# A change to a kernel

A Trainium2 kernel in Tile. Each change is traced through the code before it is run; then its result is given, and at the end why.

## The inputs

From the reference program:

~~~python
D_MODEL = 1024
BATCH = 1
SEQ = 512
DEPTH = 2
CHUNK = 64
EPS = 1e-6
CONV_CH = D_MODEL // 2
CONV_WIDTH = 31
GLA_HEADS = 4
GLA_DK = D_MODEL // 16
GLA_DV = D_MODEL // 8
GLA_GATE_RANK = 16
GLA_GATE_TAU = 16.0
FOX_HEADS = 16
FOX_HD = D_MODEL // FOX_HEADS
Q_BLOCK = 128
PEER_HEADS = 8
PEER_NKEYS = 128
PEER_N = PEER_NKEYS * PEER_NKEYS
PEER_QDIM = 256
PEER_TOPK = 16
PEER_TOKEN_BLOCK = 128
EVEN_IN = 2 * CONV_CH + 2 * GLA_HEADS * GLA_DK + 2 * GLA_HEADS * GLA_DV + GLA_GATE_RANK
ODD_IN = 3 * FOX_HEADS * FOX_HD + FOX_HEADS
kernel_name = 'hybrid_conv_gla_fox_peer_trunk'
_drawn_inputs = setup_inputs
def setup_inputs(seed: int = 0) -> dict:
    key = jax.random.key(seed)
    ks = iter(jax.random.split(key, 32))
    n_even = (DEPTH + 1) // 2
    n_odd = DEPTH // 2
    f32 = jnp.float32
    D = D_MODEL
    def nrm(shape, scale):
        return jax.random.normal(next(ks), shape, f32) * scale
    def gain(shape):
        return 1.0 + 0.05 * jax.random.normal(next(ks), shape, f32)
    return {
        'x': nrm((BATCH, SEQ, D), 1.0),
        'ev_norm_mix': gain((n_even, D)),
        'ev_w_in': nrm((n_even, D, EVEN_IN), D ** -0.5),
        'ev_conv_w': nrm((n_even, CONV_WIDTH, CONV_CH), CONV_WIDTH ** -0.5),
        'ev_conv_b': nrm((n_even, CONV_CH), 0.02),
        'ev_conv_ln_g': gain((n_even, CONV_CH)),
        'ev_conv_ln_b': nrm((n_even, CONV_CH), 0.02),
        'ev_gate_w2': nrm((n_even, GLA_GATE_RANK, GLA_HEADS * GLA_DK), GLA_GATE_RANK ** -0.5),
        'ev_gate_b': nrm((n_even, GLA_HEADS * GLA_DK), 0.1),
        'ev_gla_norm_g': gain((n_even, GLA_DV)),
        'ev_w_out': nrm((n_even, CONV_CH + GLA_HEADS * GLA_DV, D), (CONV_CH + GLA_HEADS * GLA_DV) ** -0.5),
        'od_norm_mix': gain((n_odd, D)),
        'od_w_in': nrm((n_odd, D, ODD_IN), D ** -0.5),
        'od_fgate_b': jax.random.uniform(next(ks), (n_odd, FOX_HEADS), f32, minval=1.0, maxval=4.0),
        'od_q_norm_g': gain((n_odd, FOX_HD)),
        'od_k_norm_g': gain((n_odd, FOX_HD)),
        'od_w_out': nrm((n_odd, FOX_HEADS * FOX_HD, D), (FOX_HEADS * FOX_HD) ** -0.5),
        'ffn_norm': gain((DEPTH, D)),
        'peer_wq': nrm((DEPTH, D, PEER_HEADS * PEER_QDIM), D ** -0.5),
        'peer_keys': nrm((DEPTH, PEER_HEADS, 2, PEER_NKEYS, PEER_QDIM // 2), (PEER_QDIM // 2) ** -0.5),
        'peer_u': nrm((DEPTH, PEER_N, D), D ** -0.5),
        'peer_v': nrm((DEPTH, PEER_N, D), (PEER_HEADS * PEER_TOPK) ** -0.5),
    }
def setup_inputs(seed=0):
    import zlib
    import numpy as np
    out = dict(_drawn_inputs(seed))
    spreads = {}
    factors = {'ev_conv_b': 2.751,
     'ev_conv_ln_b': 5.342,
     'ev_gate_b': 3.252,
     'od_q_norm_g': 5.149,
     'od_k_norm_g': 5.409,
     'ffn_norm': 4.326}
    for name, (base, spread) in spreads.items():
        noise = np.random.default_rng([zlib.crc32(name.encode()), seed]).standard_normal(out[name].shape)
        drawn = base * np.exp(spread * noise) if base else spread * noise
        out[name] = jnp.asarray(drawn.astype(out[name].dtype))
    for name, factor in factors.items():
        out[name] = (out[name] * factor).astype(out[name].dtype)
    return out
~~~

## The kernel

This version passes the check below. Parts that the changes do not touch are left out, as marked.

~~~python
import concourse.bass as bass
import concourse.tile as tile
from concourse import mybir
F32 = mybir.dt.float32
F32R = mybir.dt.float32r
BF16 = mybir.dt.bfloat16
I32 = mybir.dt.int32
U32 = mybir.dt.uint32
U8 = mybir.dt.uint8
AF = mybir.ActivationFunctionType
ALU = mybir.AluOpType
AX = mybir.AxisListType
PSUM = bass.MemoryType.PSUM
DRAM = bass.MemoryType.DRAM
P = 128
D = 1024
T = 512
NB = T // P
KD = D // P
EPS = 1e-6
NE1 = 128
SLOTS = 128
HEADS = 8
TOPK = 16
DB = (1, 2, 3)
BLOCKS = (1, 2, 3, 0)
TD = len(DB) * P
TG = 16
NTG = TD // TG
EC = 8
KEEP = 24
ROWS = 5
LAG = 2
AHEAD = 4
WQU = 4
PLAIN = 4
QTAIL = 3
TAIL = 12
SETTLE = 7
NEG = -3.0e38
TILE = {"schedule_with_timeline_sim": True}
class Trunk:
    def __init__(self, tc, A, out):
        self.tc, self.nc, self.A, self.out = tc, tc.nc, A, out
    def split(self, raw, hi, lo, eng=None):
        first = self.nc.scalar.activation(hi, raw, AF.Copy)
        self.last_lo = (eng or self.nc.vector).tensor_tensor(lo, raw, hi.bitcast(F32), op=ALU.subtract)
        return first
    def raw(self, src):
        raw = self.ws.tile([P, D], F32, tag="raw", name="raw", bufs=4)
        self.last_raw = self.nc.sync.dma_start(raw, src)
        return raw
    def weight(self, src, shape=None, eng=None, after=None):
        nc = self.nc
        raw = self.early.pop(0) if self.early else self.raw(src)
        hi = self.ws.tile([P, D], F32R, tag="whi", name="whi", bufs=3)
        lo = self.ws.tile([P, D], F32R, tag="wlo", name="wlo", bufs=3)
        if after:
            with self.tc.issue_after(after.ins):
                self.last_hi = self.split(raw, hi, lo, eng)
        else:
            self.last_hi = self.split(raw, hi, lo, eng)
        if shape:
            a, b = shape
            hi = hi.rearrange("p (a b) -> p a b", a=a)
            lo = lo.rearrange("p (a b) -> p a b", a=a)
        return hi, lo
    def bank(self, shape=None, name="bank"):
        return self.ps.tile(shape or [P, 512], F32, tag="a", name=name, bufs=6)
    def mm3(self, out, lh, ll, rh, rl, first, last):
        mm = self.nc.tensor.matmul
        mm(out, lh, rh, start=first, stop=False)
        mm(out, lh, rl, start=False, stop=False)
        return mm(out, ll, rh, start=False, stop=last)
    def load_gain(self, i):
        self.grow = self.np.tile([P, D], F32, name="grow", bufs=1)
        self.nc.sync.dma_start(self.grow, self.A["gains"][i:i + 1].to_broadcast([P, D]))
    def norm(self, i, blocks=3):
        nc = self.nc
        pool = self.tc.tile_pool(name=f"rms{i}", bufs=1, side="right", reuse_waits="tile")
        rp = pool.__enter__()
        xs = {}
        def scale(b, dst=None):
            ss = self.np.tile([P, 1], F32, name="ss", bufs=NB)
            rs = self.np.tile([P, 1], F32, name="rs", bufs=NB)
            xs[b] = rp.tile([P, D], F32, name="xs", bufs=blocks) if dst is None else dst
            self.last_sq = nc.scalar.activation(xs[b], self.xb[b], AF.Square, accum_out=ss)
            nc.vector.tensor_scalar(ss, ss, 1.0 / D, EPS, op0=ALU.mult, op1=ALU.add)
            nc.gpsimd.tensor_tensor(rs, ss, self.mhalf, op=ALU.pow)
            nc.vector.scalar_tensor_tensor(xs[b], self.xb[b], rs, self.grow, op0=ALU.mult, op1=ALU.mult)
        def flip(b, hT):
            for c in range(2):
                p = self.bank([P, 4, P])
                for k in range(4):
                    kk = (4 * c + k) * P
                    mm = nc.tensor.transpose(p[:, k], xs[b][:, kk:kk + P], self.ident)
                hi, lo = [h[:, 4 * c:4 * c + 4, b * P:(b + 1) * P] for h in hT]
                nc.scalar.activation(hi, p, AF.Copy)
                nc.vector.tensor_tensor(lo, p, hi.bitcast(F32), op=ALU.subtract)
            return mm
        def close():
            pool.__exit__(None, None, None)
            if i + 1 < 4:
                self.load_gain(i + 1)
        return scale, flip, close
    def keep(self):
        self.kept = self.dp.tile([len(DB), P, D], F32, name="kept")
    def chain(self):
        last = []
        def run(f, *args):
            if last:
                with self.tc.issue_after(last.pop().ins):
                    last.append(f(*args))
            else:
                last.append(f(*args))
            return last[0]
        return run
    def new_hT(self):
        hi = self.hp.tile([P, KD, T], F32R, tag="hhi", name="hhi")
        lo = self.hp.tile([P, KD, T], F32R, tag="hlo", name="hlo")
        return hi, lo
    def proj_T(self, src, hT, eng=None, between=None, after=None):
        wh, wl = self.weight(src, (KD, P), eng, after)
        p = self.bank()
        for k in range(KD):
            self.mm3(p, wh[:, k], wl[:, k], hT[0][:, k], hT[1][:, k], k == 0, k == KD - 1)
            if between and k % 2:
                between()
        return p
    def rows(self, hT):
        return [[h[:, k] for k in range(KD)] for h in hT]
    def proj_nat(self, srcs, hT, lead=0, order=range(4), done=None, between=None, eng=None):
        start, rest = self.nat_parts(srcs, hT, lead, order, done, between, eng)
        for b in range(NB if lead else 0):
            start(b)
        return rest()
    def nat_parts(self, srcs, hT, lead=0, order=range(4), done=None, between=None, eng=None):
        acc = [self.bank() for _ in range(NB)]
        def load(kps):
            return [(kp, *self.weight(srcs[kp], (2, 512), eng)) for kp in kps]
        def sweep(ws, blocks):
            for kp, wh, wl in ws:
                for a in range(2):
                    k = 2 * kp + a
                    for b in blocks:
                        s = slice(b * P, (b + 1) * P)
                        mm = self.mm3(acc[b], hT[0][k][:, s], hT[1][k][:, s], wh[:, a], wl[:, a],
                                      kp == order[0] and a == 0, kp == order[-1] and a == 1)
            return mm
        first = load(order[:lead])
        def rest():
            end = 1 if done else 4
            for kp in order[lead:end]:
                sweep(load([kp]), range(NB))
                if between:
                    between()
            if done:
                ws = load(order[end:])
                done([lambda b, w=w: sweep([w], [b]) for w in ws], acc)
            return acc
        return lambda b: sweep(first, [b]), rest
    def small_weight(self, sp, src, n, name):
        nc = self.nc
        raw = sp.tile([P, KD, n], F32, name=name + "r")
        nc.sync.dma_start(raw, src)
        hi = sp.tile([P, KD, n], F32R, name=name + "h")
        lo = sp.tile([P, KD, n], F32R, name=name + "l")
        self.split(raw, hi, lo)
        return hi, lo
    def out_proj(self, w, yT, i, order=range(4), hT=None, between=None, middle=None):
        nc = self.nc
        def add(c, b, acc):
            xa = self.xb[b][:, c * 512:(c + 1) * 512]
            nc.vector.tensor_tensor(xa, xa, acc, op=ALU.add)
        def ends(sweeps, acc):
            run = self.chain()
            def finish(b):
                add(1, b, acc[b])
                if b:
                    nc.sync.dma_start(self.kept[b - 1], self.xb[b])
                    scale(b)
            for b in DB:
                for f in sweeps:
                    run(f, b)
                finish(b)
            for n, f in enumerate(sweeps):
                if hT and n == 0:
                    run(flip, 1, hT)
                    run(flip, 2, hT)
                if hT and n == 2:
                    run(flip, 3, hT)
                run(f, 0)
            finish(0)
            self.run = run
        for b, acc in enumerate(self.proj_nat(w[0], yT, order=order, between=between)):
            add(0, b, acc)
        if middle:
            middle()
        self.keep()
        self.next_norm = scale, flip, _ = self.norm(i)
        self.proj_nat(w[1], yT, order=order, done=ends)
    def log_sigmoid(self, sp, z, shape, dst):
        nc = self.nc
        e = sp.tile(shape, F32, name="ls_e", tag="t2", bufs=self.t2)
        u = sp.tile(shape, F32, name="ls_u", tag="t2", bufs=self.t2)
        nc.scalar.activation(e, z, AF.Abs)
        nc.scalar.activation(e, e, AF.Exp, scale=-1.0)
        nc.vector.tensor_scalar(u, e, 1.0, None, op0=ALU.add)
        nc.vector.tensor_scalar(dst, z, 0.0, None, op0=ALU.min)
        l = sp.tile(shape, F32, name="ls_l", tag="t2", bufs=self.t2)
# ... lines 211 to 213 left out
        nc.vector.tensor_tensor(dst, dst, u, op=ALU.add)
    def rsqrt(self, dst, src):
        nc = self.nc
        nc.scalar.activation(dst, src, AF.Ln, bias=self.epsc)
        self.last_exp = nc.scalar.activation(dst, dst, AF.Exp, scale=-0.5)
    def mix_even(self):
        nc, tc, A = self.nc, self.tc, self.A
        hT = self.new_hT()
        self.grow = self.np.tile([P, D], F32, name="grow", bufs=1)
        with tc.tile_pool(name="gain", bufs=1, side="right", reuse_waits="tile") as gp:
            g = gp.tile([1, D], F32, name="g")
            row = gp.tile([1, P], F32, name="row")
# ... lines 226 to 234 left out
        with tc.tile_pool(name="m0c", bufs=1) as sc:
# ... lines 236 to 242 left out
    def mix_even_body(self, hT, sc):
        nc, tc, A = self.nc, self.tc, self.A
        self.t2 = 5
        with tc.tile_pool(name="m0", bufs=1) as sp, tc.tile_pool(name="m0b", bufs=2) as sb:
            cw = sc.tile([P, 4, 31], F32, name="cw")
            nc.sync.dma_start(cw, A["conv_w"])
            ch = sc.tile([P, 3, 4], F32, name="ch")
            nc.sync.dma_start(ch, A["conv_c"])
            gw2 = sc.tile([17, 256], F32, name="gw2")
            nc.sync.dma_start(gw2, A["gate_w"])
            glg = sc.tile([P, 1], F32, name="glg")
            nc.sync.dma_start(glg, A["gla_g"])
            masks = sc.tile([P, 7, T // 2], U8, name="masks")
            wi = A["w_in0"]
            qT = sp.tile([P, 2, T], F32, name="qT")
            kT = sp.tile([P, 2, T], F32, name="kT")
            v = sp.tile([P, NB, 512], F32, name="v")
            la = sp.tile([P, NB, 256], F32, name="la")
            bT = sp.tile([P, 2, T], F32, name="bT")
            upad = sp.tile([P, 4, 30 + T], F32, name="upad")
            y = sp.tile([P, 4, T], F32, name="y")
            sr = sp.tile([P, 4, T], F32, name="sr")
            qe = sp.tile([P, 2, T], F32, name="qe")
            kd = sp.tile([P, 2, T], F32, name="kd")
            eb = sp.tile([P, 2, NB], F32, name="eb")
            kn = sp.tile([P, 2, 3, P], F32, name="kn")
            st = sp.tile([P, 2, 3, P], F32, name="st")
            at = sp.tile([P, 4, NB, P], F32, name="at")
# ... lines 271 to 273 left out
            def pump(n):
                for _ in range(min(n, len(later))):
                    later.pop(0)()
            PEFROM = (31, 31, 20, 0)
            conv = {}
            def taps(i, j0, j1):
                for j in range(j0, j1):
                    u, w = upad[:, i, j:j + T], cw[:, i, j:j + 1]
                    if j >= PEFROM[i]:
                        if j == PEFROM[i]:
                            conv[i] = self.ps.tile([P, T], F32, tag="b", name="pc", bufs=2)
                        dg = sb.tile([P, P], F32, name="dg", bufs=3)
# ... lines 286 to 295 left out
            def glu(i, mid=None):
                pv = self.proj_T(wi[i], hT, nc.gpsimd if i == 0 else None)
                if mid:
                    mid()
                pg2 = self.proj_T(wi[4 + i], hT)
                sg = sb.tile([P, T], F32, name="sg", tag="t2", bufs=self.t2)
                with tc.issue_after(self.last_ln.ins):
                    self.last_sigmoid = nc.scalar.activation(sg, pg2, AF.Sigmoid)
                nc.vector.tensor_tensor(upad[:, i, 30:], pv, sg, op=ALU.mult)
                for j in range(0, 31, 4):
                    later.append(lambda j=j: taps(i, j, min(j + 4, 31)))
            def ends(i):
                f = sb.tile([P, T], F32, name="f", tag="t2", bufs=self.t2)
                nc.scalar.activation(f, bT[:, i], AF.Exp)
                nc.vector.tensor_copy(eb[:, i], f.rearrange("p (b t) -> p b t", b=NB)[:, :, P - 1])
                nc.gpsimd.tensor_tensor(qe[:, i], qT[:, i], f, op=ALU.mult)
                f2 = sb.tile([P, NB, P], F32, name="f", tag="t2", bufs=self.t2)
                nc.gpsimd.tensor_tensor(f2, b4[:, i, :, P - 1:P].to_broadcast([P, NB, P]), b4[:, i], op=ALU.subtract)
                nc.scalar.activation(f2, f2, AF.Exp)
                nc.gpsimd.tensor_tensor(kd[:, i], kT[:, i], f2.rearrange("p b t -> p (b t)"), op=ALU.mult)
# ... lines 316 to 330 left out
            def diagonal(i):
                p = [self.bank([P, NB, P]) for h in range(2)]
                for b in range(NB):
                    t = slice(b * P, (b + 1) * P)
                    for h in range(2):
                        s = slice(h * 64, (h + 1) * 64)
                        nc.tensor.matmul(p[h][:, b], kT[s, i, t], qT[s, i, t], start=True, stop=True)
                for h in range(2):
                    nc.vector.tensor_tensor(at[:, 2 * i + h], p[h], self.ident[:, None, :].to_broadcast([P, NB, P]),
                                            op=ALU.mult)
            def factors(i, l):
# ... lines 342 to 344 left out
                f = sb.tile([P, T], F32, name="f", tag="t2", bufs=self.t2)
# ... lines 346 to 350 left out
                kf = sb.tile([P, T], F32, name="kf", bufs=3)
                qf = sb.tile([P, T // 2], F32, name="qf", bufs=3)
# ... lines 353 to 356 left out
            def level(i, l):
# ... lines 358 to 360 left out
                if l >= 0:
# ... lines 362 to 370 left out
                    for h in range(2):
                        dst = at[:, 2 * i + h].rearrange("p b t -> p (b t)")
                        dst = dst.rearrange("p (n h m) -> p n h m", h=2, m=m)[:, :, 1]
                        nc.vector.copy_predicated(dst, mk, p[h].rearrange("p (n m) -> p n m", m=m))
            def values(lead=0):
                acc = self.proj_nat(A["w_v0"][0], self.rows(hT), lead, between=lambda: both(1))
                for b in range(NB):
                    nc.scalar.activation(v[:, b], acc[b], AF.Copy)
            gh, gl = self.small_weight(sc, A["w_glr"], 16, "wg")
            glrT = sp.tile([17, T], F32, name="glrT")
            first = nc.vector.memset(glrT, 1.0)
            def gate():
                pg = self.bank([16, 512])
                for k in range(KD):
                    self.mm3(pg, gh[:, k], gl[:, k], hT[0][:, k], hT[1][:, k], k == 0, k == KD - 1)
                nc.vector.tensor_copy(glrT[0:16], pg)
            def exp_set():
                with tc.issue_after(self.last_sigmoid.ins):
                    nc.scalar.preload_act_table_set("natural_log_exp_and_others")
            def decays():
                exp_set()
                for hb in range(2):
                    pz = self.bank([P, 2, 256])
                    for bb in range(2):
                        b = 2 * hb + bb
                        nc.tensor.matmul(pz[:, bb], glrT[:, b * P:(b + 1) * P], gw2, start=True, stop=True)
                    self.log_sigmoid(sb, pz, [P, 2, 256], la[:, 2 * hb:2 * hb + 2])
            def sums(i):
                p = self.bank()
                for b in range(NB):
                    nc.tensor.matmul(p[:, b * P:(b + 1) * P], la[:, b, i * P:(i + 1) * P], self.tri[:, 0:P],
                                     start=True, stop=True)
                nc.scalar.activation(bT[:, i], p, AF.Copy, scale=1.0 / 16.0)
            def qk(i):
                p = self.proj_T(wi[8 + i], hT)
                nc.scalar.activation(qT[:, i], p, AF.Copy, scale=0.125)
                pump(1)
                p = self.proj_T(wi[10 + i], hT)
                nc.scalar.activation(kT[:, i], p, AF.Copy)
                pump(1)
            def load_masks():
                for l in range(7):
                    mf = sb.tile([P, T // 2], F32, name="mf", tag="t2", bufs=self.t2)
                    nc.sync.dma_start(mf, A["masks"][:, l])
                    nc.gpsimd.tensor_copy(masks[:, l], mf)
# ... lines 416 to 436 left out
            def both(n):
                for _ in range(n):
                    if gla:
                        gla.pop(0)()
                    pump(1)
            def gates(i):
                p = self.proj_T(wi[12 + i], hT, between=lambda: both(1))
                nc.scalar.activation(sr[:, i], p, AF.Copy)
                e = sb.tile([P, T], F32, name="sg", tag="t2", bufs=self.t2)
                nc.scalar.activation(e, p, AF.Exp, scale=-1.0)
                nc.scalar.activation(e, e, AF.Ln, bias=1.0)
                nc.scalar.activation(e, e, AF.Exp, scale=-1.0)
                nc.vector.tensor_tensor(sr[:, i], sr[:, i], e, op=ALU.mult)
# ... lines 450 to 457 left out
            def attend(hd):
# ... lines 459 to 467 left out
                sq = sb.tile([P, T], F32, name="sq", tag="t2", bufs=self.t2)
                nc.scalar.activation(sq, po, AF.Square)
                return po, sq
            def finish(hd, p, sq):
                pn = self.ps.tile([P, T], F32, tag="b", name="pn", bufs=2)
                nc.tensor.matmul(pn, self.o128, sq, start=True, stop=True)
                rs = sb.tile([P, T], F32, name="rs", tag="t2", bufs=self.t2)
                self.rsqrt(rs, pn)
                nc.vector.tensor_tensor(rs, p, rs, op=ALU.mult)
                nc.vector.scalar_tensor_tensor(sr[:, hd], rs, glg, sr[:, hd], op0=ALU.mult, op1=ALU.mult)
                return self.split(sr[:, hd], yb[0][:, 4 + hd], yb[1][:, 4 + hd])
            def centre():
                pm = self.bank()
                for i in range(4):
                    nc.tensor.matmul(pm, self.o512, y[:, i], start=(i == 0), stop=(i == 3))
                for i in range(4):
                    nc.vector.tensor_tensor(y[:, i], y[:, i], pm, op=ALU.subtract)
            def scale():
                pq = self.bank()
                for i in range(4):
                    sq = sb.tile([P, T], F32, name="sq", tag="t2", bufs=self.t2)
                    nc.scalar.activation(sq, y[:, i], AF.Square)
                    nc.tensor.matmul(pq, self.o512, sq, start=(i == 0), stop=(i == 3))
                rs = sb.tile([P, T], F32, name="rs", tag="t2", bufs=self.t2)
                self.rsqrt(rs, pq)
                for i in range(4):
                    e = nc.gpsimd if i % 2 else nc.vector
                    e.tensor_tensor(y[:, i], y[:, i], rs, op=ALU.mult)
            centre()
            both(len(gla))
            yb = self.new_hT()
            scale()
            a0 = attend(0)
            a1 = attend(1)
# ... lines 502 to 506 left out
            last = finish(3, *a3)
            with tc.issue_after(last.ins):
                for i in range(4):
                    nc.scalar.activation(y[:, i], y[:, i], AF.Silu, scale=ch[:, 1, i:i + 1], bias=ch[:, 2, i:i + 1])
                    self.split(y[:, i], yb[0][:, i], yb[1][:, i])
            self.out_proj(A["w_out0"], self.rows(yb), 1, (2, 3, 0, 1))
            self.hT = None
    def mix_odd(self):
        nc, tc, A = self.nc, self.tc, self.A
        with tc.issue_after(self.last_gelu.ins), tc.issue_after(self.last_act.ins):
            nc.scalar.preload_act_table_set("natural_log_exp_and_others")
        hT = self.new_hT()
        with tc.tile_pool(name="m1c", bufs=1) as sc:
            start, rest = self.nat_parts(A["w_v1"][0], self.rows(hT), 2, eng=nc.gpsimd)
            scale, flip, close = self.norm(2)
            for b in range(NB):
                scale(b)
                flip(b, hT)
                start(b)
            close()
            self.mix_odd_body(hT, sc, rest)
    def mix_odd_body(self, hT, sc, rest):
        nc, tc, A = self.nc, self.tc, self.A
        self.t2 = 4
        with tc.tile_pool(name="m1", bufs=1) as sp:
            pool = tc.tile_pool(name="m1b", bufs=2)
            sb = pool.__enter__()
            qkg = sc.tile([P, 2], F32, name="qkg")
            nc.sync.dma_start(qkg, A["qk_g"])
            nc.vector.tensor_scalar(qkg[:, 0:1], qkg[:, 0:1], 0.125, None, op0=ALU.mult)
            fb = sc.tile([16, 1], F32, name="fb")
            nc.sync.dma_start(fb, A["fgate_b"])
            nmask = sc.tile([P, P], BF16, name="nmask")
            nmf = sc.tile([P, P], F32, name="nmf")
            nc.sync.dma_start(nmf, A["negmask"])
            nc.vector.tensor_copy(nmask, nmf)
            idb = sc.tile([P, P], BF16, name="idb")
            nc.vector.tensor_copy(idb, self.ident)
            v = sp.tile([P, NB, D], F32, name="v")
            def vproj(c, acc):
                for b in range(NB):
                    nc.scalar.activation(v[:, b, c * 512:(c + 1) * 512], acc[b], AF.Copy)
# ... lines 549 to 553 left out
            fz = sb.tile([16, T], F32, name="fz", tag="t2", bufs=self.t2)
            nc.vector.tensor_scalar(fz, pf, fb, None, op0=ALU.add)
            self.log_sigmoid(sb, fz, [16, T], fz)
            lfn = sp.tile([P, NB, 16], F32, name="lfn")
            cT = sp.tile([16, 2, T], F32, name="cT")
            def sums_in():
                pl = self.bank([P, NB, 16])
                for b in range(NB):
                    nc.tensor.transpose(pl[:, b], fz[:, b * P:(b + 1) * P], self.ident[0:16, 0:16])
                nc.vector.tensor_copy(lfn, pl)
            def sums_out():
                pc = self.bank([16, T])
                for b in range(NB):
                    nc.tensor.matmul(pc[:, b * P:], lfn[:, b], self.tri[:, 0:T - b * P], start=(b == 0),
                                     stop=(b == NB - 1), skip_group_check=True)
                nc.vector.tensor_copy(cT[:, 0], pc)
                nc.vector.tensor_scalar(cT[:, 1], pc, -1.0, None, op0=ALU.mult)
            wi = A["w_in1"]
            oT = sp.tile([P, KD, T], F32R, name="ohi"), sp.tile([P, KD, T], F32R, name="olo")
            aug, PT, po = {}, {}, {}
            qk = [[sp.tile([66, 2, T], F32, name=f"{x}a{j}") for j in range(2)] for x in "qk"]
# ... lines 575 to 578 left out
            def project(hp, w, between=None):
                p = self.proj_T(wi[8 * w + hp], hT, between=between)
                sq = sb.tile([P, T], F32, name="sq", tag="t2", bufs=self.t2)
                nc.scalar.activation(sq, p, AF.Square)
                squares[hp, w] = p, sq
            def normalise(hp, w):
# ... lines 585 to 587 left out
                rs = sb.tile([P, T], F32, name="rs", tag="t2", bufs=self.t2)
# ... lines 589 to 597 left out
            def logits(u):
# ... lines 599 to 604 left out
                nm = sb.tile([P, 1], F32, name="nm", bufs=4)
                nc.vector.tensor_reduce(nm, pS[:, 0:n], axis=AX.X, op=ALU.max, negate=True)
                e = sb.tile([P, T], F32, name="pr", bufs=4)
                den = sb.tile([P, 1], F32, name="den", bufs=4)
# ... lines 609 to 612 left out
            def flip(u):
                hp, h, i = u
                if i == 0:
                    PT[hp, h] = sb.tile([P, NB, T], F32, name="PT")
                n = (i + 1) * P
                e = pr.pop(u)
                pT = self.bank([P, NB, P])
                for kb in range(i + 1):
                    nc.tensor.transpose(pT[:, kb], e[:, kb * P:(kb + 1) * P], self.ident)
                dst = PT[hp, h][:, 0:i + 1, i * P:n]
                if i == 3:
                    nc.scalar.activation(dst, pT[:, 0:i + 1], AF.Copy)
                else:
                    nc.vector.tensor_copy(dst, pT[:, 0:i + 1])
            def values(hp, h):
                if h == 0:
                    po[hp] = self.ps.tile([P, T], F32, tag="b", name="po", bufs=2)
                pt = PT.pop((hp, h))
                hd = 2 * hp + h
                for kb in range(NB):
                    nc.tensor.matmul(po[hp][h * 64:(h + 1) * 64, kb * P:], v[:, kb, hd * 64:(hd + 1) * 64],
                                     pt[:, kb, kb * P:], start=(kb == 0), stop=(kb == NB - 1), skip_group_check=True)
                if h == 1:
                    p = po.pop(hp)
                    nc.scalar.activation(oT[0][:, hp], p, AF.Copy)
                    nc.vector.tensor_tensor(oT[1][:, hp], p, oT[0][:, hp].bitcast(F32), op=ALU.subtract)
            units = [(hp, h, i) for hp in range(8) for h in range(2) for i in range(NB)]
            AHEAD = 3
            at = iter(range(len(units) + AHEAD + 1))
            def unit():
                n = next(at, None)
                if n is None:
                    return
                if n < len(units):
                    logits(units[n])
                if 0 <= n - AHEAD < len(units):
                    flip(units[n - AHEAD])
                if n - AHEAD - 1 >= 0 and units[n - AHEAD - 1][2] == NB - 1:
                    values(*units[n - AHEAD - 1][:2])
# ... lines 652 to 665 left out
    def open_x(self):
        self.xp = self.tc.tile_pool(name=f"x{self.nx}", bufs=1, side="right")
        self.nx += 1
        x = self.xp.__enter__().tile([P, NB - 1, D], F32, name="x")
        self.xb = [self.x0] + [x[:, b] for b in range(NB - 1)]
    def close_x(self):
        self.xp.__exit__(None, None, None)
    def peer(self, L):
        nc, tc, A = self.nc, self.tc, self.A
        with tc.tile_pool(name=f"ph{L}", bufs=1) as hp0:
            h0 = hp0.tile([P, D], F32, name="h0")
# ... lines 677 to 687 left out
            def last():
                self.run(flip, 0, hT)
                close()
                self.close_x()
            with tc.tile_pool(name=f"pe{L}", bufs=1) as sp, tc.tile_pool(name=f"pb{L}", bufs=2) as sb:
                self.peer_body(L, hT, h0, last, sp, sb)
    def topk(self, sb, s, n, v, i):
        nc = self.nc
        nc.vector.max(v[:, 0:8], s)
        nc.vector.max_index(i[:, 0:8], v[:, 0:8], s)
        t = sb.tile([P, n], F32, name="tk", tag=f"tk{n}")
        nc.vector.match_replace(t, v[:, 0:8], s, NEG)
        nc.vector.max(v[:, 8:16], t)
        nc.vector.max_index(i[:, 8:16], v[:, 8:16], t)
    def route(self, sb, s, E, SC, hd):
        nc = self.nc
        n = NB
        v1 = sb.tile([P, n, 2, TOPK], F32, name="v1")
        i1 = sb.tile([P, n, 2, TOPK], U32, name="i1")
# ... lines 707 to 709 left out
        cand = sb.tile([P, n, 64], F32, name="cand")
# ... lines 711 to 715 left out
        j = sb.tile([P, n, TOPK], U32, name="j")
        for b in range(n):
            self.topk(sb, cand[:, b], 64, SC[:, b, hd], j[:, b])
        dx = sb.tile([P, 2, n, TOPK], BF16, name="dx")
# ... lines 720 to 722 left out
        jf = sb.tile([P, n, TOPK], F32, name="jf")
        nc.vector.tensor_copy(jf, j)
        pl = sb.tile([P, 2, n, TOPK], BF16, name="pl")
        nc.vector.tensor_copy(pl[:, 0], jf)
        bits = sb.tile([P, 3, n, TOPK], U32, name="bits")
        j2 = sb.tile([P, 3, n, TOPK], F32, name="j2")
# ... lines 729 to 733 left out
        oh = sb.tile([P, 2 * n, TOPK * TOPK], BF16, name="oh")
# ... lines 735 to 747 left out
    def gates(self, sb, SC):
        nc = self.nc
        shp = [P, NB * HEADS, TOPK]
        s = SC.rearrange("p b h k -> p (b h) k")
        d = sb.tile([P, NB * HEADS], F32, name="gd")
        nc.vector.tensor_copy(d, s[:, :, 0])
        nc.vector.tensor_tensor(s, s, d[:, :, None].to_broadcast(shp), op=ALU.subtract)
        nc.scalar.activation(s, s, AF.Exp)
        nc.vector.tensor_reduce(d, s, axis=AX.X, op=ALU.add)
        nc.vector.reciprocal(d, d)
        nc.vector.tensor_tensor(s, s, d[:, :, None].to_broadcast(shp), op=ALU.mult)
    def peer_body(self, L, hT, h0, last, sp, sb):
        nc, tc, A = self.nc, self.tc, self.A
# ... lines 761 to 764 left out
        G = self.dp.tile([NTG, P, NE1 * TG], F32, name="G")
        aside = self.dp.tile([NE1 - KEEP, P, TD], F32, name="aside")
        E = sp.tile([P, 2, NB, HEADS, TOPK], F32, name="E")
        S = sp.tile([P, NB, HEADS, TOPK], F32, name="S")
        ids = sp.tile([P, SLOTS], I32, name="ids")
        idf = sp.tile([P, SLOTS], F32, name="idf")
        dots = sp.tile([P, SLOTS], F32, name="dots")
        sT = [sp.tile([P, 4, P], F32, name=f"sT{b}") for b in range(nd)]
        kept = [sp.tile([P, TD], F32, name=f"act{e}") for e in range(KEEP)]
        def pump(q, n):
            done = []
            for _ in range(min(int(n), len(q))):
                f, args = q.pop(0)
                done.append(f(*args))
            return [f for f in done if f]
        def u_step(e, eng=None):
# ... lines 781 to 783 left out
            else:
                p = self.ps.tile([P, TD], F32, tag="b", name="pu", bufs=2)
# ... lines 786 to 789 left out
            a = sb.tile([P, TD], F32, name="xact", bufs=3) if put_by else kept[e - (NE1 - KEEP)]
# ... lines 791 to 794 left out
        def g_u(s):
            r = gp.tile([P, D], F32, name="gr", tag="gat")
            nc.gpsimd.indirect_dma_start(out=r, out_offset=None, in_=uN,
                                         in_offset=bass.IndirectOffsetOnAxis(ap=ids[:, s:s + 1], axis=0))
            return lambda: nc.vector.tensor_tensor_reduce(r, r, h0, 1.0, 0.0, ALU.mult, ALU.add,
                                                          accum_out=dots[:, s:s + 1])
        def g_w():
            self.last_gelu = nc.scalar.activation(dots, dots, AF.Gelu)
            nc.vector.tensor_tensor(dots, dots, S[:, 0].rearrange("p h k -> p (h k)"), op=ALU.mult)
        def g_v(s):
            r = gp.tile([P, D], F32, name="gr", tag="gat")
            nc.gpsimd.indirect_dma_start(out=r, out_offset=None, in_=vF,
                                         in_offset=bass.IndirectOffsetOnAxis(ap=ids[:, s:s + 1], axis=0))
            return lambda: nc.vector.scalar_tensor_tensor(self.x0, r, dots[:, s:s + 1], self.x0,
                                                          op0=ALU.mult, op1=ALU.add)
        def g_end():
            gpool.__exit__(None, None, None)
            self.open_x()
            for b in range(nd):
                nc.sync.dma_start(self.xb[DB[b]], self.kept[b])
        def flip(b):
            p = self.bank([P, 3, P])
            for j, t in enumerate((E[:, 0, DB[b]], E[:, 1, DB[b]], S[:, DB[b]])):
                nc.tensor.transpose(p[:, j], t.rearrange("p h k -> p (h k)"), self.ident)
            nc.scalar.activation(sT[b][:, 0:3], p, AF.Copy)
            nc.scalar.activation(sT[b][:, 3], p[:, 2], AF.Copy, scale=-1.0)
        def gate4(ub, b, tg, g):
            t0 = tg * TG + 4 * g
            if g == 0:
                self.big = ub.tile([P, NE1, TG], F32, name="big", bufs=2)
            a2 = ub.tile([P, 4, P], F32, name="a2", bufs=3)
            a1 = ub.tile([P, 4, P], F32, name="a1", bufs=3)
# ... lines 827 to 835 left out
            def multiply():
                p = self.bank([P, 4, P])
                for t in range(4):
                    nc.tensor.matmul(p[:, t], a2[:, t], a1[:, t], start=True, stop=True)
                nc.scalar.activation(big[:, :, g * 4:g * 4 + 4].rearrange("p e t -> p t e"), p, AF.Copy)
                if g == TG // 4 - 1:
                    nc.sync.dma_start(G[b * (P // TG) + tg], big.rearrange("p e t -> p (e t)"))
# ... lines 843 to 846 left out
        gpool = tc.tile_pool(name=f"pg{L}", bufs=ROWS, side="right")
        gp = gpool.__enter__()
        with tc.tile_pool(name=f"pr{L}", bufs=2, reuse_waits="tile") as rb:
            for hd in range(HEADS):
                qT = []
                for w in range(2):
                    p = self.proj_T(A["wq"][L, 2 * hd + w], hT, nc.gpsimd if w and hd else None,
                                    after=None if hd else self.last_sq)
                    q = rb.tile([P, T], F32, name="q", bufs=5)
                    nc.scalar.activation(q, p, AF.Copy)
                    qT.append(q)
                kt = rb.tile([P, 2, P], F32, name="kt")
                nc.sync.dma_start(kt, A["keysT"][L, hd])
                sd = rb.tile([P, NB, 256], F32, name="sd")
# ... lines 861 to 873 left out
        order = [*range(NE1 - KEEP, NE1), *range(NE1 - KEEP)]
        gcs, ats = {}, {}
        def fetch(n):
            m = n + AHEAD
            if m % EC == 0 and m < NE1:
                e = order[m]
                gcs[m] = vb.tile([P, NTG, EC * TG], F32, name="gc")
                with tc.issue_after(self.last_raw.ins):
                    nc.sync.dma_start(gcs[m], G[:, :, e * TG:(e + EC) * TG].rearrange("g p n -> p g n"))
            if 0 <= n < NE1 and (e := order[n]) < NE1 - KEEP and n % 2 == 0:
                ats[n] = vb.tile([P, 2, TD], F32, name="at", bufs=3)
                with tc.issue_after(self.last_raw.ins):
                    nc.sync.dma_start(ats[n], aside[e:e + 2].rearrange("e p t -> p e t"))
        def prepare(n):
            e, r = order[n], n % EC
            a = kept[e - (NE1 - KEEP)] if e >= NE1 - KEEP else ats[n - n % 2][:, n % 2]
            lo0 = self.last_lo
            vh, vl = self.weight(vN[e], (2, 512))
            lo, hi = self.last_lo, self.last_hi
            w = gcs[n - r][:, :, r * TG:(r + 1) * TG]
            with tc.issue_after(lo0.ins):
                nc.vector.tensor_tensor(w, w, a.rearrange("p (g t) -> p g t", t=TG), op=ALU.mult)
            wh = vb.tile([P, TD], F32R, name="wh", bufs=3)
            wl = vb.tile([P, TD], F32R, name="wl", bufs=3)
            with tc.issue_after(hi.ins):
                self.split(w, *[t.rearrange("p (g t) -> p g t", t=TG) for t in (wh, wl)])
            return lo, (n, vh, vl, wh, wl)
        ready = []
        groups = [(b, tg) for b in range(nd) for tg in range(P // TG)]
        gathers = [(g_u, (s,)) for s in range(SLOTS)]
        first = nu + PLAIN
        ng, nq = 4 * len(groups) / (NE1 - TAIL - first), len(gathers) / (NE1 - LAG - QTAIL - nu)
        cg = cq = 0.0
        products, rows = [], [[] for _ in range(LAG)]
        upool = tc.tile_pool(name=f"pu{L}", bufs=2, reuse_waits="tile")
        vpool = tc.tile_pool(name=f"pv{L}", bufs=2, reuse_waits="tile")
        ub, vb = upool.__enter__(), None
        gates = [(gate4, (ub, b, tg, g)) for b, tg in groups for g in range(TG // 4)]
        while nu < NE1:
            if vb and nu == NE1 - 1:
                ready.append(prepare(0))
            lo, mm = u_step(nu)
            nu += 1
            with tc.issue_after(mm.ins):
                for f in products:
                    f()
                if nu == first:
                    for b in range(nd):
                        flip(b)
            products = []
            if nu >= first:
                cg += ng
                products = pump(gates, cg)
                cg -= int(cg)
            if not (gates or products or vb):
                upool.__exit__(None, None, None)
                vb = vpool.__enter__()
                opened = nu
            if vb and nu == opened + SETTLE:
                for n in range(-AHEAD, AHEAD):
                    fetch(n)
            with tc.issue_after(lo.ins):
                for f in rows.pop(0):
                    f()
            cq += nq
            rows.append(pump(gathers, cq))
            cq -= int(cq)
        assert vb and not (gates or products or gathers or any(rows))
        ready.append(prepare(1))
        g_w()
        acc = [[self.bank(name="acc") for _ in range(2)] for _ in range(nd)]
        def v_sweep(tiles, b):
            s = slice(b * P, (b + 1) * P)
            for n, vh, vl, wh, wl in tiles:
                for wt, vt in ((wh, vh), (wh, vl), (wl, vh)):
                    for c in range(2):
                        nc.tensor.matmul(acc[b][c], wt[:, s], vt[:, c], start=(n == 0 and wt is wh and vt is vh),
                                         stop=(n == NE1 - 1 and wt is wl))
        gathers = [(g_v, (s,)) for s in range(SLOTS)]
        nq, cq, done, tail = len(gathers) / (NE1 - 10), 0.0, False, []
        rows = [[] for _ in range(LAG)]
        for n in range(NE1):
            fetch(n + AHEAD)
            lo, tile = ready.pop(0) if ready else prepare(n)
            tail.append(tile)
            if n < NE1 - 3:
                for b in range(nd):
                    v_sweep(tail, b)
                tail.clear()
            with tc.issue_after(lo.ins):
                for f in rows.pop(0):
                    f()
            cq += nq
            rows.append(pump(gathers, cq))
            cq -= int(cq)
            if not gathers and not any(rows) and not done:
                done = True
                g_end()
        vpool.__exit__(None, None, None)
        assert done
        for b in range(nd):
            v_sweep(tail, b)
            for c in range(2):
                xa = self.xb[DB[b]][:, c * 512:(c + 1) * 512]
                nc.vector.tensor_tensor(xa, xa, acc[b][c], op=ALU.add)
    def build(self, stop=4, first=0):
        nc, tc, A = self.nc, self.tc, self.A
        with tc.tile_pool(name="const", bufs=1) as cp, tc.tile_pool(name="ws", bufs=1) as self.ws, \
                tc.tile_pool(name="hp", bufs=1) as self.hp, tc.tile_pool(name="np", bufs=1) as self.np, \
                tc.tile_pool(name="dp", bufs=2, space=DRAM) as self.dp, \
                tc.tile_pool(name="ps", bufs=1, space=PSUM) as self.ps:
            self.nx = 0
            self.x0 = cp.tile([P, D], F32, name="x0")
            self.open_x()
            cst = cp.tile([P, 5 * P + T], F32, name="cst")
            nc.sync.dma_start(self.x0, A["x"][0:P])
            nc.sync.dma_start(cst[:, 0:P], A["consts"][:, 0:P])
            self.ident, self.iota, self.o512, self.o128, self.b64 = [cst[:, i * P:(i + 1) * P] for i in range(5)]
            self.tri = cst[:, 5 * P:]
            self.orow = A["consts"][0:1, 5 * P:]
            sc = cp.tile([P, 2], F32, name="sc")
            self.last_gelu = self.last_act = nc.vector.memset(sc[:, 0:1], -0.5)
            nc.vector.memset(sc[:, 1:2], EPS)
            self.mhalf, self.epsc = sc[:, 0:1], sc[:, 1:2]
            self.steps = cp.tile([P, 2, TOPK, TOPK], BF16, name="steps")
            self.stf = cp.tile([P, 2, TOPK], F32, name="stf")
            self.cst, self.early = cst, []
            for i, f in enumerate((self.mix_even, lambda: self.peer(0), self.mix_odd, lambda: self.peer(1))):
                if first <= i < stop:
                    f()
            for b in range(NB):
                nc.sync.dma_start(self.out[b * P:(b + 1) * P], self.xb[b])
            self.close_x()
def layouts(np, **a):
    c = np.ascontiguousarray
    a = {k: np.asarray(v) for k, v in a.items()}
    def stat(w):
        n = w.shape[1] // P
        return c(w.reshape(KD, P, n, P).transpose(2, 1, 0, 3).reshape(n, P, D))
    def mov(w):
        n = w.shape[1] // 512
        return c(w.reshape(4, 2, P, n, 512).transpose(3, 0, 2, 1, 4).reshape(n, 4, P, D))
    def col(g):
        return c(g.reshape(-1, P).T)
# ... lines 1018 to 1043 left out
    same = (i[:, None] // 64 == i[None, :] // 64)
    d["consts"] = c(np.concatenate([
        np.eye(P, dtype=f), np.tile(i.astype(f), (P, 1)), np.full((P, P), 1 / 512, f), np.full((P, P), 1 / 128, f),
        same.astype(f) / f(64), (i[:, None] <= i[None, :]).astype(f), np.ones((P, T - P), f)], 1))
    d["steps"] = np.tile(np.array([[0, 16, 24, 32, 40, 44, 48, 52, *range(56, 64)], [*range(TOPK)]], f), (P, 1, 1))
    d["negmask"] = np.where(i[None, :] > i[:, None], f(-1e30), f(0)).astype(f)
    ms = []
    for l in range(7):
# ... lines 1052 to 1054 left out
        ms.append(np.tile(ok[:, (i // m) % 2 == 1], (1, NB)))
    d["masks"] = c(np.stack(ms, 1).astype(f))
    return d
def build(tc, stop=4, first=0, **aps):
    out = aps.pop("out")
    aps["v"] = aps["vF"].rearrange("(l e p) d -> l e p d", l=2, e=NE1)
    Trunk(tc, aps, out).build(stop, first)
def kernel(**inputs):
# ... lines 1063 to 1067 left out
    aps = {n: nc.dram_tensor(f"in_{n}_dram", a.shape, mybir.dt.from_np(a.dtype), kind="ExternalInput").ap()
           for n, a in arrays.items()}
    aps["out"] = nc.dram_tensor("out_0_dram", (T, D), F32, kind="ExternalOutput").ap()
# ... lines 1071 to 1075 left out
~~~

## The check

Each version is built for the chip and then run in the instruction-level simulator with its race detector on. The run must end, and the outputs must be finite and agree with the reference within bounds. A version can fail by a data race, a semaphore race, a deadlock, NaN or inf, wrong values, a read of memory that it has not written, or a refusal by the build. The simulator fills memory that was never written with NaN and refuses most reads of bytes that still belong to an earlier tile. Tile gives a tile its slot at its first write; tiles of one tag take their slots in the order in which the code first writes them, while other ready work may be reordered; a deadlock over slots is found when the kernel is built. The race detector takes semaphore waits and drains, with what follows from them, as order. Queue order serves between TensorE's matmuls and transposes, except in the row-tile case below; on another engine it does not order a compute instruction's write after an earlier compute instruction's read, whatever the distance. It also counts as data races, when nothing orders them, two engines on one PSUM bank and 32-partition quadrant, reads included; two matmuls from different row tiles of one tiling mode into one bank and quadrant; and two Pool instructions in which different Q7 cores both read or both write the same 16 partitions, the cores being counted from each operand's start partition. A wait on an engine's compute instruction covers its earlier compute instructions. Most reads of SBUF or PSUM bytes last written under another tensor's name are refused, padding included.

## Change 1, to the kernel above

~~~diff
--- before.py
+++ after.py
@@ -50,11 +50,14 @@
         raw = self.ws.tile([P, D], F32, tag="raw", name="raw", bufs=4)
         self.last_raw = self.nc.sync.dma_start(raw, src)
         return raw
-    def weight(self, src, shape=None, eng=None, after=None):
+    def weight(self, src, shape=None, eng=None, after=None, pool=None):
         nc = self.nc
         raw = self.early.pop(0) if self.early else self.raw(src)
-        hi = self.ws.tile([P, D], F32R, tag="whi", name="whi", bufs=3)
-        lo = self.ws.tile([P, D], F32R, tag="wlo", name="wlo", bufs=3)
+        if pool:
+            hi, lo = [pool.tile([P, D], F32R, name=x) for x in ("vhi", "vlo")]
+        else:
+            hi = self.ws.tile([P, D], F32R, tag="whi", name="whi", bufs=3)
+            lo = self.ws.tile([P, D], F32R, tag="wlo", name="wlo", bufs=3)
         if after:
             with self.tc.issue_after(after.ins):
                 self.last_hi = self.split(raw, hi, lo, eng)
@@ -88,9 +91,9 @@
             nc.vector.tensor_scalar(ss, ss, 1.0 / D, EPS, op0=ALU.mult, op1=ALU.add)
             nc.gpsimd.tensor_tensor(rs, ss, self.mhalf, op=ALU.pow)
             nc.vector.scalar_tensor_tensor(xs[b], self.xb[b], rs, self.grow, op0=ALU.mult, op1=ALU.mult)
-        def flip(b, hT):
+        def flip(b, hT, other=False):
             for c in range(2):
-                p = self.bank([P, 4, P])
+                p = self.ps.tile([P, 4, P], F32, tag="b", name="fl", bufs=2) if other else self.bank([P, 4, P])
                 for k in range(4):
                     kk = (4 * c + k) * P
                     mm = nc.tensor.transpose(p[:, k], xs[b][:, kk:kk + P], self.ident)
@@ -134,20 +137,22 @@
         for b in range(NB if lead else 0):
             start(b)
         return rest()
-    def nat_parts(self, srcs, hT, lead=0, order=range(4), done=None, between=None, eng=None):
-        acc = [self.bank() for _ in range(NB)]
-        def load(kps):
-            return [(kp, *self.weight(srcs[kp], (2, 512), eng)) for kp in kps]
+    def nat_parts(self, srcs, hT, lead=0, order=range(4), done=None, between=None, eng=None, pool=None):
+        acc = []
+        def load(kps, pool=None):
+            return [(kp, *self.weight(srcs[kp], (2, 512), None if pool else eng, pool=pool)) for kp in kps]
         def sweep(ws, blocks):
             for kp, wh, wl in ws:
                 for a in range(2):
                     k = 2 * kp + a
                     for b in blocks:
+                        if b == len(acc):
+                            acc.append(self.bank())
                         s = slice(b * P, (b + 1) * P)
                         mm = self.mm3(acc[b], hT[0][k][:, s], hT[1][k][:, s], wh[:, a], wl[:, a],
                                       kp == order[0] and a == 0, kp == order[-1] and a == 1)
             return mm
-        first = load(order[:lead])
+        first = load(order[:lead], pool)
         def rest():
             end = 1 if done else 4
             for kp in order[lead:end]:
@@ -511,19 +516,23 @@
                     self.split(y[:, i], yb[0][:, i], yb[1][:, i])
             self.out_proj(A["w_out0"], self.rows(yb), 1, (2, 3, 0, 1))
             self.hT = None
-    def mix_odd(self):
+    def odd_begin(self):
         nc, tc, A = self.nc, self.tc, self.A
         with tc.issue_after(self.last_gelu.ins), tc.issue_after(self.last_act.ins):
             nc.scalar.preload_act_table_set("natural_log_exp_and_others")
         hT = self.new_hT()
-        with tc.tile_pool(name="m1c", bufs=1) as sc:
-            start, rest = self.nat_parts(A["w_v1"][0], self.rows(hT), 2, eng=nc.gpsimd)
-            scale, flip, close = self.norm(2)
-            for b in range(NB):
-                scale(b)
-                flip(b, hT)
-                start(b)
-            close()
+        norm = self.norm(2, NB)
+        pool = tc.tile_pool(name="lead", bufs=2, side="right", reuse_waits="tile")
+        start, rest = self.nat_parts(A["w_v1"][0], self.rows(hT), 2, eng=nc.gpsimd, pool=pool.__enter__())
+        def close():
+            pool.__exit__(None, None, None)
+            norm[2]()
+        self.odd = hT, rest, close
+        return hT, norm, start
+    def mix_odd(self):
+        hT, rest, close = self.odd
+        close()
+        with self.tc.tile_pool(name="m1c", bufs=1) as sc:
             self.mix_odd_body(hT, sc, rest)
     def mix_odd_body(self, hT, sc, rest):
         nc, tc, A = self.nc, self.tc, self.A
@@ -893,8 +902,8 @@
             w = gcs[n - r][:, :, r * TG:(r + 1) * TG]
             with tc.issue_after(lo0.ins):
                 nc.vector.tensor_tensor(w, w, a.rearrange("p (g t) -> p g t", t=TG), op=ALU.mult)
-            wh = vb.tile([P, TD], F32R, name="wh", bufs=3)
-            wl = vb.tile([P, TD], F32R, name="wl", bufs=3)
+            wh = wb.tile([P, TD], F32R, name="wh")
+            wl = wb.tile([P, TD], F32R, name="wl")
             with tc.issue_after(hi.ins):
                 self.split(w, *[t.rearrange("p (g t) -> p g t", t=TG) for t in (wh, wl)])
             return lo, (n, vh, vl, wh, wl)
@@ -906,6 +915,7 @@
         cg = cq = 0.0
         products, rows = [], [[] for _ in range(LAG)]
         upool = tc.tile_pool(name=f"pu{L}", bufs=2, reuse_waits="tile")
+        wpool = tc.tile_pool(name=f"pw{L}", bufs=3, reuse_waits="tile")
         vpool = tc.tile_pool(name=f"pv{L}", bufs=2, reuse_waits="tile")
         ub, vb = upool.__enter__(), None
         gates = [(gate4, (ub, b, tg, g)) for b, tg in groups for g in range(TG // 4)]
@@ -927,7 +937,7 @@
                 cg -= int(cg)
             if not (gates or products or vb):
                 upool.__exit__(None, None, None)
-                vb = vpool.__enter__()
+                wb, vb = wpool.__enter__(), vpool.__enter__()
                 opened = nu
             if vb and nu == opened + SETTLE:
                 for n in range(-AHEAD, AHEAD):
@@ -947,8 +957,9 @@
             for n, vh, vl, wh, wl in tiles:
                 for wt, vt in ((wh, vh), (wh, vl), (wl, vh)):
                     for c in range(2):
-                        nc.tensor.matmul(acc[b][c], wt[:, s], vt[:, c], start=(n == 0 and wt is wh and vt is vh),
-                                         stop=(n == NE1 - 1 and wt is wl))
+                        mm = nc.tensor.matmul(acc[b][c], wt[:, s], vt[:, c], start=(n == 0 and wt is wh and vt is vh),
+                                              stop=(n == NE1 - 1 and wt is wl))
+            return mm
         gathers = [(g_v, (s,)) for s in range(SLOTS)]
         nq, cq, done, tail = len(gathers) / (NE1 - 10), 0.0, False, []
         rows = [[] for _ in range(LAG)]
@@ -971,11 +982,25 @@
                 g_end()
         vpool.__exit__(None, None, None)
         assert done
+        if L == 0:
+            hN, (scale, put, _), start = self.odd_begin()
+            scale(0)
+        run = self.chain()
         for b in range(nd):
-            v_sweep(tail, b)
+            run(v_sweep, tail, b)
             for c in range(2):
                 xa = self.xb[DB[b]][:, c * 512:(c + 1) * 512]
                 nc.vector.tensor_tensor(xa, xa, acc[b][c], op=ALU.add)
+            if L == 0:
+                scale(DB[b])
+                if b == 1:
+                    run(put, 0, hN, True)
+        if L == 0:
+            for b in DB:
+                run(put, b, hN, True)
+                run(start, b - 1)
+            run(start, NB - 1)
+        wpool.__exit__(None, None, None)
     def build(self, stop=4, first=0):
         nc, tc, A = self.nc, self.tc, self.A
         with tc.tile_pool(name="const", bufs=1) as cp, tc.tile_pool(name="ws", bufs=1) as self.ws, \
~~~

### Trace

1. The hunks in order.
   - `weight` gains `pool`; with it, hi/lo are `vhi`/`vlo` of that pool instead of `whi`/`wlo`.
   - Norm `flip` gains `other`: PSUM tag "b" (2 banks) instead of "a" (6).
   - `nat_parts` creates accumulator banks lazily and passes `pool` to the lead loads only.
   - `mix_odd` is split: `odd_begin` opens `rms2` with 4 `xs` slots and `lead` with bufs=2; `mix_odd` closes both, then opens `m1c`.
   - `wh`/`wl` move to `wpool` (bufs=3), which brackets `vpool`.
   - `v_sweep` returns its last matmul.
   - The end of `peer_body` chains sweeps, norms, flips and lead sweeps when L is 0.

2. Is `if b == len(acc)` right for every caller? With lead=0 the first sweep takes `range(NB)`: lengths 0,1,2,3 match b=0,1,2,3, and later sweeps find length 4. With `done`, `end = 1`, so `order[0:1]` has filled `acc` before `ends` runs. With lead=2, `start` is called as 0,1,2 (`run(start, b - 1)`) and then 3. No index is skipped, and banks were already taken at first write. The start flag `kp == order[0] and a == 0` is met once per bank.

3. Do the lead weights exhaust a tag? `load(order[:2], pool)` makes two pairs. The passing code names `sT{b}` in a list over a bufs=1 pool and keeps all three alive, so the name acts as the tag; `vhi` and `vlo` thus have two slots each for two tiles. If they had used `whi` (bufs=3), `tail` with n=125,126,127 would hold all three; the separate pool avoids that. `raw` is freed by its own split. `None if pool else eng` sends the subtraction to VectorE on SBUF operands, which is legal and gives the same value.

4. PSUM at the end of the peer. `acc` holds all 6 "a" banks: 3 blocks by 2 halves. `put` with True uses "b", whose earlier tiles belong to finished steps. Could `start(0)` starve? By then `v_sweep` for b=0,1,2 and the six adds are all earlier in the code. The four lead banks need four freed banks; the adds of blocks 0 and 1 release exactly that many, and none depends on a lead sweep. After the starts 4 banks stay held, as when the old `mix_odd` entered its body with its four accumulators written.

5. The TensorE chain by hand: sweep 0, sweep 1, put 0, sweep 2, put 1, start 0, put 2, start 1, put 3, start 2, start 3. Put 0 needs `xs[0]`, made by `scale(0)` from `x0`. Does any link wait on something later? `scale(0)` needs only the gather updates of `x0`, and `assert done` stands before it. Put 1 needs `scale(1)`, emitted after the adds of b=0. Put 3 needs `scale(3)`, emitted after the adds of b=2, whose sweep precedes it. No backward edge appears. `v_sweep`, `put` and `start` each return a matmul or transpose, so `.ins` exists; `tail` has three entries, so `mm` is bound.

6. Are all four normalised blocks held? `scale` runs for 0,1,2,3, and `xs` has 4 slots through `self.norm(2, NB)`; `ss` and `rs` have `bufs=NB`. With 3 slots, `scale(3)` would depend on the put of block 0, which would still precede it. `grow` holds gain 2, loaded by the closing of norm 1. `load_gain(3)` comes with `norm[2]()` in `mix_odd`, after all scales, and Tile orders that overwrite after its readers.

7. Who writes `hN` before `start` reads? `put(b)` fills all 8 k slices of block b, c=0 and 1, in hi and lo. `start(b)` reads only columns of block b, after its put. The `hhi`/`hlo` slot (bufs=1) has to leave the peer's `hT`, read last by projections and expert steps; the `while nu < NE1` loop has ended. `rest()` sweeps run in the body, later than all puts.

8. Residual rows: `self.xb` is replaced in `open_x`, called from `g_end` before `odd_begin`. `xb[1..3]` are filled by DMA from `kept`, then added to, and `scale(DB[b])` follows the two adds of its block. The value equals what the old `mix_odd` normalised. `x0` receives no further write in the peer.

9. Space. Right side at the end: x 12 KiB, `xs` 4×4 = 16 KiB, lead 2×2×4 = 16 KiB, total 44 KiB. Left there: `wpool` 3×2×1.5 = 9 KiB. In the passing peak, `vpool` held gc 2×12 = 24 KiB, at 3×3 = 9 KiB, wh/wl 9 KiB, and `gpool` 20 KiB on the right: 62 KiB against 53 KiB now above the same base. While `vpool` is open its content plus `wpool` is the old total. No new peak arises here. `mix_odd` closes 32 KiB before opening `m1c`, so the body has no more beside it than before.

10. Pool order. Left: upool exits, wpool and vpool enter, vpool exits, wpool exits, then pb, pe, ph. Right: x, rms2, lead; closed lead then rms2. Crossing of sides already occurs with `gpool` leaving while `vpool` is open. `wb` is bound in the same branch as `vb`, and the first `prepare` is guarded by `vb`. The three tail pairs of `wh`/`wl` fit bufs=3 and now stay inside an open pool until the last sweep.

11. Could memory taken by `xs` or `vhi` still have readers in the old `vpool` or `gpool`? Those readers are earlier in the code: the splits of `prepare(127)` and the gather updates. Both new pools carry `reuse_waits="tile"`, and Tile generates the semaphores. A DMA into `raw` touches only `ws`.

12. Activation tables: the preload sits behind `last_gelu` and `last_act`. `g_w` and all expert steps were emitted earlier, so both names hold final values if the unseen line of `u_step` sets `last_act`. Afterwards only Square and Copy follow until the body. The Trainium skill's ScalarE activation page says a function missing from the active set gives wrong values silently; no Gelu of peer 0 is left after this point.

13. With L=1 nothing opens; the chain only orders the three sweeps, and `wpool` closes. `self.run` from `out_proj` is not overwritten, as the new `run` is local. `last_sq` of norm 2 is replaced by norm 3 before peer 1 uses it. The local `flip` of `peer_body` is not shadowed, since the norm's is called `put`.

14. PSUM bank sharing between engines: puts are in "b" banks, adds read "a" banks, and each reuse goes through a tile release. The Trainium skill's PSUM page asks for guarding by bank and quadrant, which whole-bank tiles give. Part of `peer`, `u_step` and the start of the odd body are left out, so their use of `rest` is taken only as the unchanged call.

15. Weighing: no fault followed. The riskiest new access is `start(0)` writing a bank that `acc[0]` held; the add `nc.vector.tensor_tensor(xa, xa, acc[b][c], op=ALU.add)` frees it earlier in the code, and no cycle leads back. The forecast is a pass, with residual doubt in pool bookkeeping.

Verdict before the run: it passes the check (chance of passing: 86 in 100).

### Result

The version passed the check.

## Why change 1 passed

A near version deadlocked:

~~~text
DeadlockException: Deadlock detected!
Tile grow_14647 (needed by I-14648, InstDMACopy from kernel.py::80) is waiting for a slot of tag 'grow' (without tag= or offset=, a tile's tag is its name) of pool 'np' (bufs=1); all of that tag's slots are held by grow_2108.
Tile whi_14703 (needed by I-14705, InstActivation from kernel.py::46) is waiting for a slot of tag 'whi' (without tag= or offset=, a tile's tag is its name) of pool 'ws' (bufs=3); all of that tag's slots are held by whi_14393, whi_14404, whi_14415.
[cut]
~~~

From that version to this one:

~~~diff
--- before.py
+++ after.py
@@ -903,6 +903,6 @@
             with tc.issue_after(lo0.ins):
                 nc.vector.tensor_tensor(w, w, a.rearrange("p (g t) -> p g t", t=TG), op=ALU.mult)
-            wh = vb.tile([P, TD], F32R, name="wh", bufs=3)
-            wl = vb.tile([P, TD], F32R, name="wl", bufs=3)
+            wh = wb.tile([P, TD], F32R, name="wh")
+            wl = wb.tile([P, TD], F32R, name="wl")
             with tc.issue_after(hi.ins):
                 self.split(w, *[t.rearrange("p (g t) -> p g t", t=TG) for t in (wh, wl)])
@@ -916,4 +916,5 @@
         products, rows = [], [[] for _ in range(LAG)]
         upool = tc.tile_pool(name=f"pu{L}", bufs=2, reuse_waits="tile")
+        wpool = tc.tile_pool(name=f"pw{L}", bufs=3, reuse_waits="tile")
         vpool = tc.tile_pool(name=f"pv{L}", bufs=2, reuse_waits="tile")
         ub, vb = upool.__enter__(), None
@@ -937,5 +938,5 @@
             if not (gates or products or vb):
                 upool.__exit__(None, None, None)
-                vb = vpool.__enter__()
+                wb, vb = wpool.__enter__(), vpool.__enter__()
                 opened = nu
             if vb and nu == opened + SETTLE:
@@ -1000,4 +1001,5 @@
                 run(start, b - 1)
             run(start, NB - 1)
+        wpool.__exit__(None, None, None)
     def build(self, stop=4, first=0):
         nc, tc, A = self.nc, self.tc, self.A
~~~

The weak place is the lifetime of the last three `wh`/`wl` pairs. `v_sweep(tail, b)` reads them after `vpool.__exit__`, while `odd_begin` opens `rms2` and `lead` before those sweeps. The chain also puts `run(put, 0, hN, True)` between sweep 1 and sweep 2.

In the near version the pairs lay in `vb`. Space closed with `vpool` could go to `xs` or `vhi`/`vlo`, whose first writes then wait for sweep 2. Sweep 2 waits by the chain for put 0, and put 0 needs `xs[0]`. That closes a cycle if `xs[0]` took such space; an overlap with `vhi`/`vlo` alone would not delay put 0 by this path. Which tile overlapped is not shown, because the message is cut.

The message fits. `whi_14393`, `whi_14404` and `whi_14415` hold all three `whi` slots, likely the tail's `vh`, so the tail sweeps never finish. `grow_2108` is still held, so the norm's scales never finish either. Both printed waits are downstream.

Here `wb = wpool` stays open until `wpool.__exit__` after `run(start, NB - 1)`, so later pools cannot take those bytes. What remains in `vpool` was last read by code already emitted. The former kernel opened no pool between the exit and the tail sweeps and had no put among them. The rule, that reused space waits for its old readers, is drawn from the code and the repair; the printed part of the message names only tag slots.

On a chip. No chip run of this version is shown, and a pass in the simulator leaves that open.

The trace in hindsight. Step 10 came nearest: the tail pairs "now stay inside an open pool until the last sweep". It never said what that prevents.

Step 5 is false in "needs only the gather updates of `x0`": `scale(0)` also writes `xs[0]`, so it needs that tile's space, whose old readers can be tail sweeps when `wh`/`wl` sit in `vpool`.

Step 15 is false in "The riskiest new access is `start(0)`": the near version failed with the same bank code, and the differing lines concern only the pool of `wh`/`wl`.

Step 9's 53 against 62 KiB recounts correctly. The result settles the doubt about pool bookkeeping and slots. Step 12 rested on an unseen line of `u_step`, step 14 on left-out parts of `peer` and the odd body.

To carry over. When a change opens new pools between a pool's exit and late reads of its tiles, check whether the new tiles' first writes can wait for those reads while an `issue_after` chain puts the reads behind users of the new tiles.
